# A change to a kernel

A Trainium2 kernel in Tile for eight cores. Each change is traced through the code before it is run; then its result is given, and at the end why.

## The inputs

From the reference program:

~~~python
D_MODEL = 1024
BATCH = 1
SEQ = 1024
DEPTH = 1
CTX_LEN = 256
GRID_W = 64
D_CONV = 1024
CONV_W = 3
N_HEADS = 8
DK = 64
DV = 128
D_MLSTM = N_HEADS * DV
D_FF = 4 * D_MODEL
CHUNK = 128
N_DIR = 2
N_BRANCH = 2
EPS = 1e-6
STATE_SPLITS = (N_HEADS * DK, D_MLSTM, N_DIR * N_HEADS, N_DIR * N_HEADS)
REST_SPLITS = (N_HEADS * DK, D_MLSTM, D_CONV, D_CONV, D_CONV, N_BRANCH * D_MODEL)
COL_SPLITS = STATE_SPLITS + REST_SPLITS
D_IN = sum(COL_SPLITS)
N_STATE_COLS = sum(STATE_SPLITS)
COL_OFFSETS = tuple(np.cumsum(COL_SPLITS)[:-1].tolist())
STATE_OFFSETS = tuple(np.cumsum(STATE_SPLITS)[:-1].tolist())
F_GATE_OFFSET = N_HEADS * DK + D_MLSTM + N_DIR * N_HEADS
kernel_name = "hybrid_conv_mlstm_prefix_dit"
_drawn_inputs = setup_float32
def setup_float32(seed: int = 0) -> dict:
    key = jax.random.key(0)
    ks = jax.random.split(key, 20)
    def nrm(k, shape, s):
        return jax.random.normal(k, shape, jnp.float32) * s
    b_in = nrm(ks[7], (DEPTH, D_IN), 0.02)
    b_in = b_in.at[:, F_GATE_OFFSET:F_GATE_OFFSET + N_DIR * N_HEADS].add(
        jnp.tile(jnp.linspace(3.0, 6.0, N_HEADS), N_DIR))
    return {
        "x": nrm(ks[0], (BATCH, SEQ, D_MODEL), 1.0),
        "c": nrm(ks[1], (BATCH, D_MODEL), 1.0),
        "ctx": nrm(ks[2], (BATCH, CTX_LEN, D_MODEL), 1.0),
        "c_ctx": nrm(ks[3], (D_MODEL,), 1.0),
        "w_mod": nrm(ks[4], (DEPTH, D_MODEL, 6 * D_MODEL), 0.5 * D_MODEL ** -0.5),
        "b_mod": nrm(ks[5], (DEPTH, 6 * D_MODEL), 0.02),
        "norm1_w": 1.0 + nrm(ks[6], (DEPTH, D_MODEL), 0.02),
        "w_in": nrm(ks[8], (DEPTH, D_MODEL, D_IN), D_MODEL ** -0.5),
        "b_in": b_in,
        "conv_w": nrm(ks[9], (DEPTH, CONV_W, D_CONV), 0.5),
        "mlstm_norm_w": 1.0 + nrm(ks[10], (DEPTH, D_MLSTM), 0.02),
        "w_conv_out": nrm(ks[11], (DEPTH, D_CONV, D_MODEL), D_CONV ** -0.5),
        "w_mlstm_out": nrm(ks[12], (DEPTH, D_MLSTM, D_MODEL), D_MLSTM ** -0.5),
        "w_out": nrm(ks[13], (DEPTH, D_MODEL, D_MODEL), D_MODEL ** -0.5),
        "norm2_w": 1.0 + nrm(ks[14], (DEPTH, D_MODEL), 0.02),
        "w_ff1": nrm(ks[15], (DEPTH, D_MODEL, D_FF), D_MODEL ** -0.5),
        "w_ff2": nrm(ks[16], (DEPTH, D_FF, D_MODEL), D_FF ** -0.5),
        "final_norm_w": 1.0 + nrm(ks[17], (D_MODEL,), 0.02),
    }
def setup_float32(seed=0):
    import zlib
    import numpy as np
    out = dict(_drawn_inputs(seed))
    spreads = {}
    factors = {'ctx': 24.792,
     'c_ctx': 27.344,
     'norm1_w': 6.798,
     'mlstm_norm_w': 64.0,
     'norm2_w': 48.784,
     'final_norm_w': 8.045,
     'w_mlstm_out': 3.082}
    for name, (base, spread) in spreads.items():
        noise = np.random.default_rng([zlib.crc32(name.encode()), seed]).standard_normal(out[name].shape)
        drawn = base * np.exp(spread * noise) if base else spread * noise
        out[name] = __import__('jax').numpy.asarray(drawn.astype(out[name].dtype))
    for name, factor in factors.items():
        out[name] = (out[name] * factor).astype(out[name].dtype)
    return out
def setup_inputs():
    return {k: jnp.asarray(v).astype(jnp.bfloat16) for k, v in setup_float32(0).items()}
~~~

## The kernel

This version passes the check below. Parts that the changes do not touch are left out, as marked.

~~~python
from contextlib import ExitStack
from concourse import bass, mybir
from concourse.libnrt import PhysicalAddress, get_dma_mask_from_physical, logical_to_physical_core_id
from concourse.kernels.custom_comms.mesh import tile_mesh_allgather_device, tile_mesh_alltoall_device
F32 = mybir.dt.float32
BF16 = mybir.dt.bfloat16
ACT = mybir.ActivationFunctionType
ALU = mybir.AluOpType
P = 128
T = 1024
D = 1024
KD = 8
# ... lines 13 to 19 stand in the diff
        "conv_w": (None, None, EIGHT),
        "mlstm_norm_w": (None, EIGHT),
    }
def rev(ap):
    return ap[:, ::-1]
def kernel(tc, ins, outs):
    nc = tc.nc
    out = outs[0]
    x, c, ctx, c_ctx = ins["x"][0], ins["c"][:, :], ins["ctx"][0], ins["c_ctx"][:]
    w_mod, b_mod = ins["w_mod"][0], ins["b_mod"][:, :]
    w_in, b_in = ins["w_in"][0], ins["b_in"][:, :]
    pid = nc.partition_id()
    with ExitStack() as es:
# ... lines 33 to 36 left out
        pool = lambda name, bufs=1: es.enter_context(tc.sbuf_pool(name=name, bufs=bufs))
        cst = pool("cst")
        big = pool("big")
        wp = pool("wp", 5)
        rot = pool("rot", 2)
        sm = pool("sm", 2)
        dram = es.enter_context(tc.tile_pool(name="dram", bufs=1, space=bass.MemoryType.DRAM))
        ps_mm = es.enter_context(tc.psum_pool(name="ps_mm", bufs=4))
        ps_tr = es.enter_context(tc.psum_pool(name="ps_tr", bufs=2))
        ps_sm = es.enter_context(tc.psum_pool(name="ps_sm", bufs=2))
        def mmt(shape, dt=F32, name="mm"):
            return ps_mm.tile(shape, dt, name=name, tag="mm")
        def trt(shape, dt=BF16, name="tr"):
            return ps_tr.tile(shape, dt, name=name, tag="tr")
        def smt(shape, dt=F32, name="sm"):
            return ps_sm.tile(shape, dt, name=name, tag="sm")
# ... lines 53 to 71 left out
        wr0 = big.tile([P, KD, 388], BF16, name="wr0", tag="wr0")
        wg = big.tile([P, KD, 32], BF16, name="wg")
        wmrg = big.tile([P, KD, 2, P], BF16, name="wmrg", tag="wmrg")
# ... lines 75 to 77 left out
        load_x(0)
        load_x(1)
        nc.sync.dma_start(out=wr0[:, :, 64:128], in_=wi_v[:, :, bass.ds(pid * 64, 64)])
# ... lines 81 to 100 stand in the diff
                                pattern=[[-1, P]], channel_multiplier=1)
        identb = cst.tile([P, P], BF16, name="identb")
        nc.gpsimd.tensor_copy(out=identb[:], in_=identf[:])
# ... lines 104 to 114 left out
        nc.gpsimd.dma_start(out=vec[0:8, :], in_=ins["norm1_w"][:, :].rearrange("o (k p) -> (o k) p", p=P))
        nc.gpsimd.dma_start(out=vec[8:16, :], in_=ins["norm2_w"][:, :].rearrange("o (k p) -> (o k) p", p=P))
        nc.gpsimd.dma_start(out=vec[16:19, :], in_=ins["conv_w"][0])
        nc.gpsimd.dma_start(out=vec[19:20, :], in_=ins["mlstm_norm_w"][:, :])
        nc.gpsimd.dma_start(out=vec[20:25, :], in_=bi_v[0, 1:6, bass.ds(pid * P, P)])
        nc.gpsimd.dma_start(out=vec[25:29, :], in_=bm_v[0, 2:6, bass.ds(pid * P, P)])
        def rsqrt(dst, ss, n, scale):
            t = sm.tile([P, n], F32, name="rs_t", tag="rs_t")
            nc.gpsimd.tensor_scalar(out=t[:], in0=ss, scalar1=scale, scalar2=EPS, op0=ALU.mult, op1=ALU.add)
            nc.gpsimd.tensor_tensor(out=dst, in0=t[:], in1=halfneg[:, 0:n], op=ALU.pow)
        ps_v = trt([P, 16], BF16, name="ps_v")
# ... lines 126 to 129 left out
        nc.scalar.activation(th[:], ct[:], ACT.Tanh, scale=0.5)
        hv = cst.tile([P, 16], F32, name="hv")
        nc.vector.tensor_scalar(out=hv[:], in0=ct[:], scalar1=0.5, scalar2=None, op0=ALU.mult)
        st = cst.tile([P, 2, KD], BF16, name="st")
        nc.vector.scalar_tensor_tensor(out=st[:].rearrange("p a k -> p (a k)"), in0=th[:], scalar=1.0, in1=hv[:],
                                       op0=ALU.add, op1=ALU.mult)
        ps_m1 = smt([2, 256], name="ps_m1")
        for k in range(KD):
            nc.tensor.matmul(ps_m1[:], lhsT=st[:, :, k], rhs=wmod1[:, k].rearrange("p s d -> p (s d)"),
# ... lines 139 to 143 left out
        tile_mesh_allgather_device(tc, m1r[:], m1s[:], "R a f -> S (R a) f", replica_groups=GROUPS)
        gate_dma = nc.sync.dma_start(out=wg[:], in_=wi_v[:, :, 1536:1568])
        tc.add_manual_dep(gate_dma.ins, m1_last.ins.name, mybir.DependencyInfo(mybir.DependencyClass.Sync, mybir.DependencyReason.DATA))
        nc.sync.dma_start(out=wr0[:, :, 0:64], in_=wi_v[:, :, bass.ds(pid * 64 + 1568, 64)])
        load_x(2)
        load_x(3)
        nc.sync.dma_start(out=wr0[:, :, 260:388], in_=w6[:, :, 0, bass.ds(pid * P, P)])
# ... lines 151 to 154 left out
        for s in range(2):
            nc.sync.dma_start(out=wmrg[:, :, s, :], in_=w6[:, :, 4 + s, bass.ds(pid * P, P)])
        wmod2 = big.tile([P, KD, 4, P], BF16, name="wmod2", tag="wmod2")
        for s in range(4):
            nc.sync.dma_start(out=wmod2[:, :, s, :], in_=wm_v[:, :, 2 + s, bass.ds(pid * P, P)])
        xo = big.tile([P, D], BF16, name="xo")
# ... lines 161 to 167 stand in the diff
        ss = cst.tile([P, 10], F32, name="ss")
        rstd = cst.tile([P, 10], F32, name="rstd")
        def sumsq(i):
            junk = rot.tile([P, D], BF16, name="junk", tag="junk", bufs=1)
            nc.scalar.activation(junk[:], xst[:, i, :], ACT.Square, accum_out=ss[:, i:i + 1])
        def tok_T(i):
            tp = trt([P, KD, P], BF16, name="tp")
            for k in range(KD):
                nc.tensor.transpose(tp[:, k], xst[:, i, k * P:(k + 1) * P], identb[:])
            if i in (5, 8):
                nc.scalar.copy(out=xT[:, :, i * P:(i + 1) * P], in_=tp[:])
# ... lines 179 to 196 left out
        nc.gpsimd.tensor_add(out=negib[:], in0=identf[:, 0:64], in1=identf[:, 64:128])
        nc.gpsimd.tensor_scalar(out=negib[:], in0=negib[:], scalar1=-1.0, scalar2=None, op0=ALU.mult)
# ... lines 199 to 206 left out
        G = cst.tile([P, 2, 2, 32], F32, name="G")
        nc.gpsimd.memset(G[:], 0.0)
        MR = cst.tile([1, 2, 2, 32], F32, name="MR")
# ... lines 210 to 219 stand in the diff
        nc.vector.tensor_copy(out=vt[:], in_=ps_w[:])
        nc.vector.tensor_copy(out=wr0[:, :, 256:260],
                              in_=wg[:].rearrange("p k (g h) -> p k g h", h=8)[:, :, :, bass.ds(pid, 1)].rearrange("p k g h -> p k (g h)"))
        nc.vector.tensor_copy(out=br[:, 256:260],
                              in_=bg[:].rearrange("p (g h) -> p g h", h=8)[:, :, bass.ds(pid, 1)].rearrange("p g h -> p (g h)"))
        nc.vector.tensor_scalar(out=wr0[:, :, 64:128], in0=wr0[:, :, 64:128], scalar1=0.125, scalar2=None, op0=ALU.mult)
        nc.vector.tensor_scalar(out=br[:, 64:128], in0=br[:, 64:128], scalar1=0.125, scalar2=None, op0=ALU.mult)
        ps_mt = smt([P, 2, 16], name="ps_mt")
        for s in range(2):
            nc.tensor.matmul(ps_mt[:, s], lhsT=m1r[:, s * P:(s + 1) * P], rhs=identf[0:16, 0:16], start=True, stop=True)
        modc = cst.tile([P, 2, KD, 2], F32, name="modc")
        nc.vector.tensor_copy(out=modc[:].rearrange("p s k a -> p s (k a)"), in_=ps_mt[:])
        scl = cst.tile([P, 2, KD], F32, name="scl")
        for a in range(2):
            nc.vector.scalar_tensor_tensor(out=scl[:, a], in0=modc[:, 1, :, a], scalar=1.0, in1=vt[:, 0:8],
                                           op0=ALU.add, op1=ALU.mult)
# ... lines 236 to 242 stand in the diff
            nc.vector.tensor_mul(out=gf[:], in0=wr0[:, :, 256:260], in1=scl[:, a, :].unsqueeze(2).to_broadcast([P, KD, 4]))
            nc.vector.tensor_copy(out=dst[:, :, go:go + 4], in_=gf[:])
            nc.vector.tensor_sub(out=dst[:, :, go + 4:go + 8], in0=gf[:], in1=dst[:, :, go:go + 4])
            for k in range(KD):
                nc.vector.tensor_scalar(out=dst[:, k, 0:256 - lo], in0=wr0[:, k, lo:256], scalar1=scl[:, a, k:k + 1], scalar2=None, op0=ALU.mult)
        cb = []
        for a, lo, hi in ((1, 64, 260), (0, 0, 388)):
            pc = mmt([P, 388], name="pcb")
            for k in range(KD):
                nc.tensor.matmul(pc[:, lo:hi], lhsT=shb[:, 0, k, a:a + 1].to_broadcast([P, P]), rhs=wr0[:, k, lo:hi], start=(k == 0), stop=False)
            for k in range(KD):
                nc.tensor.matmul(pc[:, 256:260], lhsT=shb[:, 1, k, a:a + 1].to_broadcast([P, P]), rhs=wr0[:, k, 256:260], start=False, stop=False)
            nc.tensor.matmul(pc[:, lo:hi], lhsT=onesb[:], rhs=br[:, lo:hi], start=False, stop=True)
            t = cst.tile([P, hi - lo], F32, name=f"cb{a}")
            nc.scalar.copy(out=t[:], in_=pc[:, lo:hi])
            cb.insert(0, t)
        cbx, cbc = cb
        for k in range(KD):
            nc.vector.tensor_scalar(out=wx[:, k, 264:392], in0=wr0[:, k, 260:388], scalar1=scl[:, 0, k:k + 1], scalar2=None, op0=ALU.mult)
        graw = cst.tile([P, 10, 8], F32, name="graw")
        to1 = big.tile([P, 8, P], BF16, name="to1")
        def proj_mm(i):
            psA = mmt([P, 392], name="psA")
            for k in range(KD):
                nc.tensor.matmul(psA[:], lhsT=xT[:, k, i * P:(i + 1) * P], rhs=wx[:, k, :], start=(k == 0), stop=(k == 7))
            return psA
        def proj_z(i, psA):
            r = rstd[:, i:i + 1]
            nc.vector.scalar_tensor_tensor(out=zsb[:, i, :, 0:128], in0=psA[:, 0:256].rearrange("p (b c) -> p b c", b=2), scalar=r,
                                           in1=cbx[:, 0:256].rearrange("p (b c) -> p b c", b=2), op0=ALU.mult, op1=ALU.add)
            tt = sm.tile([P, P], F32, name="tt", tag="tt")
            nc.vector.scalar_tensor_tensor(out=tt[:], in0=psA[:, 264:392], scalar=r, in1=cbx[:, 260:388], op0=ALU.mult, op1=ALU.add)
            nc.scalar.activation(to1[:, i - 2, :], tt[:], ACT.Tanh, scale=0.5)
        def proj_in(i):
            if i < 2:
# ... lines 278 to 281 left out
                nc.vector.scalar_tensor_tensor(out=zsb[:, i, 0, 64:128], in0=psA[:, 64:128], scalar=r, in1=cbc[:, 0:64], op0=ALU.mult, op1=ALU.add)
                nc.vector.scalar_tensor_tensor(out=zsb[:, i, 1, 0:128], in0=psA[:, 128:256], scalar=r, in1=cbc[:, 64:192], op0=ALU.mult, op1=ALU.add)
# ... lines 284 to 288 left out
        kqT = big.tile([P, KD, 130], BF16, name="kqT", tag="T2")[:, :, 0:P]
        def q_copy(g):
            nc.gpsimd.tensor_copy(out=zsb[:, 2 + 4 * g:6 + 4 * g, 0, 128:192], in_=zsb[:, 2 + 4 * g:6 + 4 * g, 0, 0:64])
        def qk_T(g):
            tq = trt([P, 2, 4, P], BF16, name="tq")
            for n in range(4):
                nc.tensor.transpose(tq[:, 0, n], zsb[:, 2 + 4 * g + n, 0, 0:128], identb[:])
            for n in range(4):
                nc.tensor.transpose(tq[:, 1, n], zsb[:, 2 + 4 * g + n, 0, 64:192], identb[:])
            nc.vector.tensor_copy(out=qT[0:64, 4 * g:4 * g + 4, :], in_=tq[0:64, 0])
            nc.scalar.copy(out=kqT[:, 4 * g:4 * g + 4, :], in_=tq[:, 1])
# ... lines 300 to 317 left out
        proj_in(6)
        tok_T(8)
# ... lines 320 to 327 stand in the diff
        hc = cst.tile([P, 2], F32, name="hc")
        def wcol(k, s):
            return wcv[:, k, s, :] if s < 3 else wmrg[:, k, s - 3, :]
        def conv_const():
# ... lines 332 to 334 left out
            nc.vector.tensor_add(out=cc3[:], in0=pcc[:], in1=vt[:, 20:25])
            nc.vector.tensor_scalar(out=hc[:], in0=cc3[:, 3:5], scalar1=0.5, scalar2=None, op0=ALU.mult)
        def conv_scale(lo, hi):
            for k in range(lo, hi):
                nc.vector.tensor_scalar(out=wcv[:, k], in0=wcv[:, k], scalar1=scl[:, 0, k:k + 1], scalar2=None, op0=ALU.mult)
        snd_c = big.tile([P, 8, P], BF16, name="snd_c")
        rcv_c = big.tile([P, 8, P], BF16, name="rcv_c")
        snd_m = big.tile([P, 8, 2, P], BF16, name="snd_m")
        rcv_m = big.tile([P, 8, 2, P], BF16, name="rcv_m")
        rB = big.tile([P, 2, 512], F32, name="rB", tag="rB")
        conv_ps = {}
        def rstd_rows(hh):
            pr = mmt([P, 4, P], name="pr")
            for n in range(4):
                for v in range(2):
                    nc.tensor.matmul(pr[:, n], lhsT=rh[:, v, hh * 4 + n:hh * 4 + n + 1].to_broadcast([P, P]), rhs=identb[:],
                                     start=(v == 0), stop=(v == 1))
            nc.scalar.copy(out=rB[:, hh], in_=pr[:].rearrange("p n t -> p (n t)"))
        def conv_mm(hh, s):
            pc = mmt([P, 512], name="pc")
            for k in range(KD):
                nc.tensor.matmul(pc[:], lhsT=wcol(k, s), rhs=xT[:, k, 256 + hh * 512:256 + hh * 512 + 512], start=(k == 0), stop=(k == 7))
            conv_ps[hh, s] = pc
        def conv_ev(hh, s):
            t = rot.tile([P, 512], BF16, name="ct", tag=f"ct{s}")
            nc.vector.tensor_mul(out=t[:], in0=conv_ps[hh, s][:], in1=rB[:, hh])
            conv_ps[hh, s] = t
        def conv_u(hh):
            gcs = rot.tile([P, 512], BF16, name="gcs", tag="gcs", bufs=1)
            nc.scalar.activation(gcs[:], conv_ps[hh, 1][:], ACT.Identity, bias=cc3[:, 1:2])
            u = rot.tile([P, 8, 64], BF16, name="u", tag="u", bufs=1)
            nc.vector.scalar_tensor_tensor(out=u[:].rearrange("p r w -> p (r w)"), in0=conv_ps[hh, 0][:], scalar=cc3[:, 0:1], in1=gcs[:],
                                           op0=ALU.add, op1=ALU.mult)
            conv_ps[hh, 'u'] = u
        def conv_g(hh):
            a2 = rot.tile([P, 8, 64], F32, name="a2", tag="junk", bufs=1)
            nc.scalar.activation(a2[:], conv_ps[hh, 'u'][:], ACT.Copy, scale=vt[:, 17:18])
            gbs = rot.tile([P, 512], BF16, name="gbs", tag="gbs", bufs=1)
            nc.scalar.activation(gbs[:], conv_ps[hh, 2][:], ACT.Identity, bias=cc3[:, 2:3])
            conv_ps[hh, 'g'] = a2, gbs
        def conv_out(hh):
            u, (a2, gbs) = conv_ps[hh, 'u'], conv_ps[hh, 'g']
            nc.vector.scalar_tensor_tensor(out=a2[:, :, 1:64], in0=u[:, :, 0:63], scalar=vt[:, 16:17], in1=a2[:, :, 1:64], op0=ALU.mult, op1=ALU.add)
            nc.vector.scalar_tensor_tensor(out=a2[:, :, 0:63], in0=u[:, :, 1:64], scalar=vt[:, 18:19], in1=a2[:, :, 0:63], op0=ALU.mult, op1=ALU.add)
            nc.gpsimd.tensor_mul(out=snd_c[:, hh * 4:(hh + 1) * 4, :], in0=gbs[:].rearrange("p (s t) -> p s t", t=P),
                                 in1=a2[:].rearrange("p (s r) w -> p s (r w)", s=4))
        def merge_ev(hh, s):
            t = sm.tile([P, 512], BF16, name="mg", tag="mg")
            nc.vector.tensor_mul(out=t[:], in0=conv_ps[hh, 3 + s][:], in1=rB[:, hh])
            nc.scalar.activation(snd_m[:, hh * 4:(hh + 1) * 4, s, :], t[:].rearrange("p (n t) -> p n t", t=P), ACT.Tanh, scale=0.5, bias=hc[:, s:s + 1])
# ... lines 385 to 389 left out
        nc.vector.tensor_mul(out=gs[:], in0=gs[:], in1=rstd[:].unsqueeze(2).to_broadcast([P, 10, 4]))
        for lo, hi, cbt, off in ((0, 2, cbc, 192), (2, 10, cbx, 256)):
            nc.vector.tensor_add(out=G[:].rearrange("p g d i -> p (g d) i")[:, :, lo:hi], in0=gs[:].rearrange("p i g -> p g i")[:, :, lo:hi],
                                 in1=cbt[:, off:off + 4].unsqueeze(2).to_broadcast([P, 4, hi - lo]))
# ... lines 394 to 400 left out
        nc.scalar.activation(ef[:], af[:], ACT.Exp, scale=-1.0)
# ... lines 402 to 406 left out
        nc.gpsimd.tensor_scalar(out=to1[:], in0=to1[:], scalar1=1.0, scalar2=None, op0=ALU.add)
# ... lines 408 to 410 left out
        lf = cst.tile([P, 64], F32, name="lf")
        nc.vector.scalar_tensor_tensor(out=lf[:], in0=fg, scalar=0.0, in1=lf1[:], op0=ALU.min, op1=ALU.subtract)
# ... lines 413 to 420 stand in the diff
        nc.tensor.matmul(ps_g[:, 1], lhsT=ig, rhs=antif[:], start=True, stop=True)
        nc.tensor.matmul(ps_g[:, 2], lhsT=lf[:], rhs=identf[:], start=True, stop=True)
# ... lines 423 to 429 left out
        nc.vector.tensor_tensor_scan(out=abm[:, 1], data0=onesf[:], data1=rows[:, 1], initial=0.0, op0=ALU.mult, op1=ALU.add)
        nc.vector.tensor_sub(out=abm[:, 0], in0=rows[:, 0], in1=abm[:, 1])
        nc.vector.tensor_tensor_scan(out=cm[:], data0=abm[:, 0], data1=abm[:, 0], initial=BIG, op0=ALU.max, op1=ALU.max)
        conv_mm(0, 0)
        qk_T(1)
        ps_c = smt([1, 2, 64], name="ps_c")
        nc.tensor.matmul(ps_c[:, 0], lhsT=cm[:, 127:128], rhs=identf[0:64, 0:64], start=True, stop=True)
        nc.tensor.matmul(ps_c[:, 1], lhsT=abm[:, 1, 127:128], rhs=identf[0:64, 0:64], start=True, stop=True)
# ... lines 438 to 442 left out
        for d in range(2):
            nc.vector.tensor_tensor_scan(out=MP[:, 0, d, 1:11], data0=crow[:, 0, d], data1=crow[:, 1, d],
                                         initial=0.0, op0=ALU.max, op1=ALU.add)
        nc.vector.tensor_sub(out=MP[:, 1, :, 0:10], in0=MP[:, 0, :, 1:11], in1=crow[:, 1])
        nc.vector.tensor_copy(out=MR[:, :, 0, 0:10], in_=MP[:, :, 0, 0:10])
        nc.vector.tensor_copy(out=MR[:, :, 1, 0:2], in_=MP[:, :, 1, 0:2][:, :, ::-1])
# ... lines 449 to 456 stand in the diff
        for d in range(2):
            nc.tensor.matmul(ps_b[:, 128:138], lhsT=hsel[:, d], rhs=dif[:, d], start=(d == 0), stop=(d == 1))
        nc.vector.tensor_scalar(out=abm[:, 2], in0=cm[:], scalar1=ps_b[0:64, 138:139], scalar2=None, op0=ALU.max)
        abt = cst.tile([64, 3, P], F32, name="abt")
        nc.vector.tensor_copy(out=abt[0:32], in_=abm[0:32])
        nc.vector.tensor_copy(out=abt[32:64], in_=abm[32:64, :, ::-1])
# ... lines 463 to 495 stand in the diff
        nc.vector.tensor_sub(out=Ev[:, 1], in0=mbv[:, 0, :, 0:10], in1=cols[:, 2, :, 0:10])
        nc.vector.scalar_tensor_tensor(out=Ev[:, 2], in0=cols[:, 1, :, 0:10], scalar=-1.0, in1=cols[:, 2, :, 0:10], op0=ALU.mult, op1=ALU.subtract)
        nc.vector.tensor_scalar(out=Ev[:, 2], in0=Ev[:, 2], scalar1=88.0, scalar2=None, op0=ALU.min)
        nc.vector.tensor_copy(out=E[:, 60:70], in_=mb[:, 128:138])
# ... lines 500 to 531 stand in the diff
                cc = cp * 2 + n
                nc.tensor.matmul(ps_d[:, n].rearrange("p d t -> p (d t)"), lhsT=identb[:], rhs=mask[:].rearrange("p d t -> p (d t)"), start=True, stop=False)
                for d in range(2):
                    r = d * 32 + cc + 2
                    for v in range(2):
                        nc.tensor.matmul(ps_d[:, n, d], lhsT=negib[:, r:r + 1].to_broadcast([P, P]), rhs=Mb[:, v, :], start=False, stop=(d == 1 and v == 1))
            for n in range(2):
                cc = cp * 2 + n
                for d in range(2):
                    nc.scalar.activation(Dt[:, cc, d], ps_d[:, n, d], ACT.Exp, bias=cols[:, 0, d, cc + 2:cc + 3])
        def dmul(cp):
# ... lines 543 to 568 stand in the diff
        hr = cst.tile([P, 8], F32, name="hr")
        y = big.tile([P, 8, P], BF16, name="y", tag="qs")
        def den(g):
            psd = smt([P, 4, 2], name="psd")
            for n in range(4):
                cc = 4 * g + n
                nc.tensor.matmul(psd[:, n], lhsT=qsT[:, cc], rhs=Cb[:, cc, :, 128], start=True, stop=False)
                for d in range(2):
                    nc.tensor.matmul(psd[:, n, d:d + 1], lhsT=Dt[:, cc, d], rhs=zsb[:, cc + 2, 1, 128:129], start=False, stop=(d == 1))
            dn = sm.tile([P, 4, 2], F32, name="dn", tag="dn")
            nc.vector.scalar_tensor_tensor(out=dn[:], in0=psd[:], scalar=-1.0, in1=EXv[:, 2, :, 4 * g + 2:4 * g + 6].rearrange("p d j -> p j d"),
                                           op0=ALU.mult, op1=ALU.max)
# ... lines 581 to 583 left out
        def hnum(cp):
            ps_n = mmt([P, 2, 2, P], name="ps_n")
            for n in range(2):
                cc = 2 * cp + n
                nc.tensor.matmul(ps_n[:, n], lhsT=qsT[:, cc], rhs=Cb[:, cc, :, 0:128], start=True, stop=False)
                for d in range(2):
                    nc.tensor.matmul(ps_n[:, n, d], lhsT=Dt[:, cc, d], rhs=zsb[:, cc + 2, 1, 0:128], start=False, stop=(d == 1))
            return ps_n
        def hsum(cp, ps_n, dn):
            for n in range(2):
                cc = 2 * cp + n
                hf = sm.tile([P, P], F32, name="hf", tag="hf")
                nc.scalar.mul(out=hf[:], in_=ps_n[:, n, 0], mul=dn[:, cc % 4, 0:1])
                nc.vector.scalar_tensor_tensor(out=hA[:, cc], in0=ps_n[:, n, 1], scalar=dn[:, cc % 4, 1:2], in1=hf[:], op0=ALU.mult, op1=ALU.add)
            for n in range(2):
                cc = 2 * cp + n
                hj = sm.tile([P, P], BF16, name="hj", tag="hj")
                nc.scalar.activation(hj[:], hA[:, cc], ACT.Square, accum_out=hss[:, cc:cc + 1])
        def yfin(g):
            for cc in range(4 * g, 4 * g + 4):
                nc.vector.scalar_tensor_tensor(out=y[:, cc], in0=hA[:, cc], scalar=hr[:, cc:cc + 1], in1=to1[:, cc, :], op0=ALU.mult, op1=ALU.mult)
        def ysend(g):
            ty = trt([P, 4, P], BF16, name="ty")
            for n in range(4):
                nc.tensor.transpose(ty[:, n], y[:, 4 * g + n], identb[:])
            nc.scalar.mul(out=snd_b[:, 4 * g:4 * g + 4, :], in_=ty[:], mul=wnh[:])
# ... lines 610 to 638 stand in the diff
        conv_mm(1, 4)
# ... lines 640 to 655 stand in the diff
                ps = mmt([P, 4, P], name=name)
                for n in range(4):
# ... lines 658 to 664 stand in the diff
        mT = big.tile([P, KD, P], BF16, name="mT", tag="qs")
# ... lines 666 to 677 stand in the diff
        mod2 = cst.tile([P, 16], F32, name="mod2")
        nc.scalar.copy(out=mod2[:], in_=ps_2[:])
        h2T = big.tile([P, KD, 130], BF16, name="h2T", tag="T2")
        nc.gpsimd.tensor_copy(out=h2T[:, :, P:P + 1], in_=mod2[:, 0:8].unsqueeze(2))
        s2 = cst.tile([P, 8], F32, name="s2")
        nc.gpsimd.tensor_scalar(out=s2[:], in0=mod2[:, 8:16], scalar1=1.0, scalar2=None, op0=ALU.add)
        nc.gpsimd.tensor_mul(out=s2[:], in0=s2[:], in1=vt[:, 8:16])
        po = [mmt([P, 512], name="psO") for _ in range(2)]
        for kh in range(2):
# ... lines 687 to 694 stand in the diff
        g1f = g1[:].rearrange("p k d -> p (k d)")
        hv2 = [slice(0, 512), slice(512, 1024)]
        def res_b(hf):
            nc.vector.tensor_add(out=x1b[:, hv2[hf]], in0=x1[:, hv2[hf]], in1=xo[:, hv2[hf]])
        def res_f(hf):
            nc.gpsimd.tensor_add(out=x1[:, hv2[hf]], in0=x1[:, hv2[hf]], in1=xo[:, hv2[hf]])
            junk = rot.tile([P, D], BF16, name="junk", tag="junk", bufs=1)
            nc.scalar.activation(junk[:, 0:512], x1[:, hv2[hf]], ACT.Square, accum_out=s4[:, hf:hf + 1])
        def h2_T(hf):
            t = trt([P, 4, P], BF16, name="th2")
            for k in range(4):
                nc.tensor.transpose(t[:, k], x1b[:, (hf * 4 + k) * P:(hf * 4 + k + 1) * P], identb[:])
            return t
        def h2_ev(hf, t):
            nc.vector.tensor_mul(out=h2T[:, hf * 4:hf * 4 + 4, 0:P], in0=t[:], in1=s2[:, hf * 4:hf * 4 + 4].unsqueeze(2).to_broadcast([P, 4, P]))
        def mul1(hf):
            nc.vector.scalar_tensor_tensor(out=x1[:, hv2[hf]], in0=po[hf][:], scalar=0.5, in1=g1f[:, hv2[hf]], op0=ALU.mult, op1=ALU.mult)
# ... lines 712 to 719 left out
        uT = big.tile([P, 32, P], BF16, name="uT", tag="wmod2")
        pf_ps = {}
        def ff1(t, ks):
            fs = range(3 * t, min(3 * t + 3, 32))
            if t not in pf_ps:
                pf_ps[t] = mmt([P, 3, 129], name="pf")
            for q, f in enumerate(fs):
                for k in ks:
# ... lines 728 to 734 stand in the diff
            pf = pf_ps[t]
            a = relu_buf[:, t % 2, 0:n * P]
            for q in range(n):
                nc.vector.scalar_tensor_tensor(out=a[:, q * P:(q + 1) * P], in0=sigB[:], scalar=cf[:, 3 * t + q:3 * t + q + 1], in1=pf[:, q, 0:P], op0=ALU.mult, op1=ALU.add)
# ... lines 739 to 750 left out
        nc.gpsimd.tensor_scalar(out=sq[:], in0=sq[:], scalar1=1.0 / D, scalar2=EPS, op0=ALU.mult, op1=ALU.add)
        sg = sm.tile([P, 2], F32, name="sg")
        nc.gpsimd.tensor_tensor(out=sg[:], in0=sq[:].to_broadcast([P, 2]), in1=pw[:], op=ALU.pow)
# ... lines 754 to 756 left out
        ps_r = smt([P, P], name="ps_r")
        for v in range(2):
            nc.tensor.matmul(ps_r[:], lhsT=sgh[:, v:v + 1].to_broadcast([P, P]), rhs=identb[:], start=(v == 0), stop=(v == 1))
        sigB = cst.tile([P, P], F32, name="sigB")
        nc.scalar.copy(out=sigB[:], in_=ps_r[:])
# ... lines 762 to 769 left out
        x2 = big.tile([P, D], F32, name="x2", tag="wmrg")
        fin = big.tile([P, D], BF16, name="fin", tag="m2")
        xw = big.tile([P, 1024], F32, name="xw", tag="rB")[:, 0:512]
        for hf in range(2):
            sl = slice(hf * 512, hf * 512 + 512)
            pz = mmt([P, 512], name="pz")
            for kq in range(4):
# ... lines 777 to 783 stand in the diff
            nc.scalar.activation(junk[:, 0:512], x2[:, sl], ACT.Square, accum_out=s4[:, 2 + hf:3 + hf])
            if hf == 0:
# ... lines 786 to 791 left out
        nc.vector.scalar_tensor_tensor(out=fin[:, 512:1024], in0=x2[:, 512:1024], scalar=r3[:], in1=fw[:, 512:1024], op0=ALU.mult, op1=ALU.mult)
        every = big.tile([P, 10, D], BF16, name="every", tag="xT")[:, 0:8]
        out_v = out[0].rearrange("(r p) d -> p r d", p=P)
        with tc.collective(replica_groups=GROUPS, shared_outs=[every], sems=2) as cc:
            phys = [logical_to_physical_core_id(lg, 0, trn_type="TRN2") for lg in range(8)]
            n_in = sum(bin(get_dma_mask_from_physical(p, phys[0])).count("1") for p in phys[1:])
            for arm in tc.SwitchCoreId([ET.Pool], n=512):
                rank = arm.logical % 8
                if rank:
                    src = int(arm) % 128
                    dst = logical_to_physical_core_id(arm.logical - rank, arm.node_id_4, trn_type="TRN2")
                    pa = PhysicalAddress.from_phys(dst, node_id=arm.node_id_4)
                    mask = get_dma_mask_from_physical(src, dst)
                    for n in range(2):
                        cc.remote_dma(every[n * 64:n * 64 + 64, rank, :], fin[n * 64:n * 64 + 64, :], remote_sem=cc.sems[n], pid=pa.pnc, routing_id=pa.rid, dma_engine_mask=mask)
# ... lines 807 to 814 left out
~~~

## The check

Each version is built for the chip and then run in the instruction-level simulator with its race detector on. The run must end, and the outputs must be finite and agree with the reference within bounds. A version can fail by a data race, a semaphore race, a deadlock, NaN or inf, wrong values, a read of memory that it has not written, or a refusal by the build. The simulator fills memory that was never written with NaN and refuses most reads of bytes that still belong to an earlier tile. Tile gives a tile its slot at its first write; tiles of one tag take their slots in the order in which the code first writes them, while other ready work may be reordered; a deadlock over slots is found when the kernel is built.

## Change 1, to the kernel above

~~~diff
--- before.py
+++ after.py
@@ -13,7 +13,6 @@
 EPS = 1e-6
 BIG = -1.0e30
 GROUPS = [list(range(8))]
-NSLOT = 9
 EIGHT = ("core_a", "core_b", "hbm")
 def input_shard_spec():
     return {
@@ -81,20 +80,20 @@
         nc.sync.dma_start(out=wr0[:, :, 128:256], in_=wi_v[:, :, bass.ds(pid * P + 512, P)])
         def kview(w, half):
             return w.rearrange("(k p) n -> p k n", p=P)[:, :, half * 512:(half + 1) * 512]
-        srcs = [kview(ins["w_conv_out"][0], hf) for hf in range(2)]
-        srcs += [kview(ins["w_mlstm_out"][0], hf) for hf in range(2)]
+        srcs = [kview(ins["w_mlstm_out"][0], hf) for hf in range(2)]
+        srcs += [kview(ins["w_conv_out"][0], hf) for hf in range(2)]
         srcs += [kview(ins["w_out"][0], hf) for hf in range(2)]
         srcs += [ins["w_ff1"][0].rearrange("(k p) n -> p k n", p=P)[:, :, nb * 512:(nb + 1) * 512] for nb in range(8)]
         srcs += [ins["w_ff2"][0][kq * 1024:(kq + 1) * 1024, hf * 512:(hf + 1) * 512].rearrange("(k p) n -> p k n", p=P)
                  for hf in range(2) for kq in range(4)]
-        wts = []
-        slots = [wp.tile([P, KD, 512], BF16, name=f"ws{i}", tag=f"ws{i}", bufs=1)[:] for i in range(5)]
-        def stream(n=1):
-            for _ in range(n):
-                if len(wts) < len(srcs):
-                    t = slots[len(wts) % NSLOT]
-                    nc.sync.dma_start(out=t, in_=srcs[len(wts)])
-                    wts.append(t)
+        wts = {}
+        def load(idx, slot):
+            wts[idx] = slot
+            return nc.sync.dma_start(out=slot, in_=srcs[idx])
+        def recycle(idx):
+            nxt = len(wts)
+            if nxt < len(srcs):
+                load(nxt, wts[idx])
         identf = cst.tile([P, P], F32, name="identf")
         nc.gpsimd.memset(identf[:], 0.0)
         nc.gpsimd.affine_select(out=identf[:], in_=identf[:], compare_op=ALU.not_equal, fill=1.0, base=0,
@@ -161,7 +160,8 @@
         nc.sync.dma_start(out=xo[:], in_=x[bass.ds(pid * P, P), :])
         fw = cst.tile([P, D], BF16, name="fw")
         nc.sync.dma_start(out=fw[:], in_=ins["final_norm_w"][:].rearrange("(o d) -> o d", o=1).to_broadcast([P, D]))
-        stream(5)
+        for i in range(5):
+            load(i, wp.tile([P, KD, 512], BF16, name=f"ws{i}", tag=f"ws{i}", bufs=1)[:])
         zsb = big.tile([P, 4096], BF16, name="zsb", tag="zsb")[:, 0:3840].rearrange("p (i b c) -> p i b c", i=10, b=2)
         qT = big.tile([P, 8, P], BF16, name="qT", tag="m2")
         xT = big.tile([P, KD, 1280], BF16, name="xT", tag="xT")
@@ -210,10 +210,10 @@
         nc.gpsimd.memset(MR[:], 0.0)
         MP = cst.tile([1, 2, 2, 12], F32, name="MP")
         nc.gpsimd.memset(MP[:], 0.0)
-        Cb = big.tile([P, 8, 2, 129], BF16, name="Cb")
+        Cb = big.tile([P, 2064], BF16, name="Cb", tag="Cb")[:].rearrange("p (c d v) -> p c d v", c=8, d=2)
         nc.gpsimd.memset(zsb[:, :, 1, 128:129], 1.0)
         nc.gpsimd.memset(qT[64:128], 0.0)
-        nc.gpsimd.memset(Cb[:], 0.0)
+        nc.gpsimd.memset(Cb, 0.0)
         ps_w = trt([P, 29], BF16, name="ps_w")
         nc.tensor.transpose(ps_w[:], vec[:], identb[0:29, 0:29])
         vt = cst.tile([P, 29], F32, name="vt")
@@ -236,7 +236,7 @@
         shb = cst.tile([P, 2, KD, 2], BF16, name="shb")
         nc.vector.tensor_copy(out=shb[:, 0], in_=modc[:, 0])
         nc.vector.tensor_sub(out=shb[:, 1], in0=modc[:, 0], in1=shb[:, 0])
-        wx = big.tile([P, KD, 392], BF16, name="wx")
+        wx = big.tile([P, KD, 512], BF16, name="wx", tag="wx")[:, :, 0:392]
         wc = big.tile([P, KD, 200], BF16, name="wc", tag="wc")
         for a, dst, go, lo in ((1, wc, 192, 64), (0, wx, 256, 0)):
             gf = sm.tile([P, KD, 4], F32, name="gf", tag="gf")
@@ -320,8 +320,8 @@
         proj_in(7)
         tok_T(9)
         wl1 = big.tile([P, 2, KD, 640], BF16, name="wl1", tag="xst")
-        slots += [wl1[:, 0, :, 0:512], wl1[:, 1, :, 0:512]]
-        stream(2)
+        for i in range(2):
+            load(6 + i, wl1[:, i, :, 0:512])
         proj_in(8)
         pcc = smt([P, 5], name="pcc")
         cc3 = cst.tile([P, 5], F32, name="cc3")
@@ -413,8 +413,10 @@
         conv_scale(3, 8)
         rstd_rows(0)
         rstd_rows(1)
-        for k in range(KD):
-            nc.scalar.activation(wmrg[:, k], wmrg[:, k], ACT.Copy, scale=scl[:, 0, k:k + 1])
+        def merge_scale(lo, hi):
+            for k in range(lo, hi):
+                nc.scalar.activation(wmrg[:, k], wmrg[:, k], ACT.Copy, scale=scl[:, 0, k:k + 1])
+        merge_scale(0, 5)
         ig = G[:, 0].rearrange("p d j -> p (d j)")
         ps_g = smt([64, 4, P], name="ps_g")
         nc.tensor.matmul(ps_g[:, 0], lhsT=ig, rhs=identf[:], start=True, stop=True)
@@ -449,8 +451,12 @@
         nc.vector.tensor_copy(out=MR[:, :, 1, 2:10], in_=MP[:, :, 1, 2:10][:, :, ::-1])
         dif = cst.tile([1, 2, 10], F32, name="dif")
         nc.vector.tensor_sub(out=dif[:], in0=MP[:, 0, :, 0:10], in1=MP[:, 1, :, 0:10])
-        conv_mm(0, 1)
-        conv_ev(0, 0)
+        ps_m2 = smt([P, 4], name="ps_m2")
+        for q in range(4):
+            for k in range(KD):
+                nc.tensor.matmul(ps_m2[:, q:q + 1], lhsT=wmod2[:, k, q, :], rhs=st[:, 0, k:k + 1], start=(k == 0), stop=(k == 7))
+        m2c = cst.tile([P, 4], F32, name="m2c")
+        nc.vector.tensor_add(out=m2c[:], in0=ps_m2[:], in1=vt[:, 25:29])
         ps_b = smt([P, 139], name="ps_b")
         nc.tensor.matmul(ps_b[:, 0:128], lhsT=onesf[0:1, :], rhs=MR[:].rearrange("o s d j -> o (s d j)"), start=True, stop=True)
         nc.tensor.matmul(ps_b[0:64, 138:139], lhsT=MR[:, 0].rearrange("o d j -> o (d j)"), rhs=onesf[0:1, 0:1], start=True, stop=True)
@@ -463,33 +469,28 @@
         mb = cst.tile([P, 138], F32, name="mb")
         nc.scalar.copy(out=mb[:], in_=ps_b[:, 0:138])
         mbv = mb[:, 0:128].rearrange("p (s d j) -> p s d j", s=2, d=2)
+        conv_ev(0, 0)
+        ps_s0 = trt([P, 4, P], F32, name="ps_s")
+        ps_s1 = trt([P, 4, P], F32, name="ps_s")
+        for g, ps_s in ((0, ps_s0), (1, ps_s1)):
+            for n in range(4):
+                nc.tensor.matmul(ps_s[:, n], lhsT=kqT[:, 4 * g + n, :], rhs=qT[:, 4 * g + n, :], start=True, stop=True)
+        ps_mr = smt([4, P], name="ps_mr")
+        nc.tensor.matmul(ps_mr[:], lhsT=m2c[:], rhs=identf[:], start=True, stop=True)
+        m2s = cst.tile([4, P], F32, name="m2s")
+        nc.scalar.copy(out=m2s[:], in_=ps_mr[:])
+        m2d = dram.tile([8, 4, P], F32, name="m2d")
         Mr = cst.tile([64, 2, P], F32, name="Mr")
         nc.gpsimd.tensor_copy(out=Mb[0:64, 0], in_=abt[:, 2])
         nc.gpsimd.tensor_sub(out=Mr[:, 0], in0=abt[:, 2], in1=Mb[0:64, 0])
         nc.gpsimd.tensor_copy(out=Mb[0:64, 1], in_=Mr[:, 0])
         nc.gpsimd.tensor_copy(out=Mb[64:128, 0], in_=Mb[0:64, 1])
         nc.gpsimd.tensor_sub(out=Mb[0:64, 1], in0=Mr[:, 0], in1=Mb[0:64, 1])
-        ps_m2 = smt([P, 4], name="ps_m2")
-        for q in range(4):
-            for k in range(KD):
-                nc.tensor.matmul(ps_m2[:, q:q + 1], lhsT=wmod2[:, k, q, :], rhs=st[:, 0, k:k + 1], start=(k == 0), stop=(k == 7))
-        m2c = cst.tile([P, 4], F32, name="m2c")
-        nc.vector.tensor_add(out=m2c[:], in0=ps_m2[:], in1=vt[:, 25:29])
-        conv_mm(0, 2)
-        ps_mr = smt([4, P], name="ps_mr")
-        nc.tensor.matmul(ps_mr[:], lhsT=m2c[:], rhs=identf[:], start=True, stop=True)
-        m2s = cst.tile([4, P], F32, name="m2s")
-        nc.scalar.copy(out=m2s[:], in_=ps_mr[:])
-        m2d = dram.tile([8, 4, P], F32, name="m2d")
-        tile_mesh_allgather_device(tc, m2d[:].rearrange("r s p -> (r s) p"), m2s[:], "R a f -> S (R a) f", replica_groups=GROUPS)
-        conv_ev(0, 1)
-        conv_u(0)
         ps_k = smt([P, 3, 64], name="ps_k")
         for q in range(3):
             nc.tensor.matmul(ps_k[:, q], lhsT=abt[:, q], rhs=identf[0:64, 0:64], start=True, stop=True)
         cols = cst.tile([P, 3, 2, 32], F32, name="cols")
         nc.scalar.copy(out=cols[:].rearrange("p q d j -> p q (d j)"), in_=ps_k[:])
-        conv_ev(0, 2)
         E = cst.tile([P, 70], F32, name="E")
         Ev = E[:, 0:60].rearrange("p (q d j) -> p q d j", q=3, d=2)
         nc.vector.tensor_sub(out=Ev[:, 0], in0=cols[:, 0, :, 0:10], in1=mbv[:, 1, :, 0:10])
@@ -500,32 +501,37 @@
         EX = cst.tile([P, 70], F32, name="EX")
         nc.scalar.activation(EX[:], E[:], ACT.Exp)
         EXv = EX[:, 0:60].rearrange("p (q d j) -> p q d j", q=3, d=2)
-        conv_g(0)
-        ps_s0 = trt([P, 4, P], F32, name="ps_s")
-        ps_s1 = trt([P, 4, P], F32, name="ps_s")
-        for g, ps_s in ((0, ps_s0), (1, ps_s1)):
-            for n in range(4):
-                nc.tensor.matmul(ps_s[:, n], lhsT=kqT[:, 4 * g + n, :], rhs=qT[:, 4 * g + n, :], start=True, stop=True)
-        conv_mm(1, 0)
         kw = big.tile([P, 1600], BF16, name="kw", tag="wc")[:, 0:1280].rearrange("p (i d k) -> p i d k", i=10, d=2)
         for lo, hi in ((0, 5), (5, 10)):
             nc.vector.tensor_mul(out=kw[:, lo:hi], in0=zsb[:, lo:hi, 0, 64:128].unsqueeze(2).to_broadcast([P, hi - lo, 2, 64]),
                                  in1=EXv[:, 0, :, lo:hi].rearrange("p d j -> p j d").unsqueeze(3).to_broadcast([P, hi - lo, 2, 64]))
         qs = big.tile([P, 8, 2, 64], BF16, name="qs", tag="qs")
-        nc.vector.tensor_mul(out=qs[:], in0=zsb[:, 2:10, 0, 0:64].unsqueeze(2).to_broadcast([P, 8, 2, 64]),
+        nc.gpsimd.tensor_mul(out=qs[:], in0=zsb[:, 2:10, 0, 0:64].unsqueeze(2).to_broadcast([P, 8, 2, 64]),
                              in1=EXv[:, 1, :, 2:10].rearrange("p d j -> p j d").unsqueeze(3).to_broadcast([P, 8, 2, 64]))
-        conv_out(0)
-        U = big.tile([P, 1552], F32, name="U", tag="wr0")[:, 0:1290].rearrange("p (j v) -> p j v", v=129)
-        for i0, n in ((0, 2), (2, 3), (8, 2), (5, 3)):
-            ps_u = smt([P, 3, 129], name="ps_u")
-            for q in range(n):
-                nc.tensor.matmul(ps_u[:, q], lhsT=kw[:, i0 + q].rearrange("p d k -> p (d k)"), rhs=zsb[:, i0 + q, 1, 0:129], start=True, stop=True)
-            nc.scalar.copy(out=U[0:64, i0:i0 + n, :], in_=ps_u[0:64, 0:n])
-            p1 = 0 if i0 == 0 else 12 - i0 - n
-            nc.scalar.copy(out=U[64:128, p1:p1 + n, :][:, ::-1, :], in_=ps_u[64:128, 0:n])
         wnh = cst.tile([P, 1], F32, name="wnh")
         nc.gpsimd.tensor_scalar(out=wnh[:], in0=vt[:, 19:20], scalar1=0.5, scalar2=None, op0=ALU.mult)
+        tile_mesh_allgather_device(tc, m2d[:].rearrange("r s p -> (r s) p"), m2s[:], "R a f -> S (R a) f", replica_groups=GROUPS)
+        m2r = cst.tile([16, P], F32, name="m2r")
+        nc.sync.dma_start(out=m2r[0:8, :], in_=m2d[:, 1, :])
+        nc.sync.dma_start(out=m2r[8:16, :], in_=m2d[:, 2, :])
+        load(5, big.tile([P, KD, 512], BF16, name="ws5", tag="wmod2")[:])
+        load(8, big.tile([P, KD, 512], BF16, name="ws8", tag="wx")[:])
+        conv_mm(0, 1)
+        conv_mm(0, 2)
+        conv_ev(0, 1)
+        U = big.tile([P, 1552], F32, name="U", tag="wr0")[:, 0:1161].rearrange("p (j v) -> p j v", v=129)
         Dt = big.tile([P, 8, 2, P], BF16, name="Dt", tag="wmod1")
+        pu = {}
+        def upd(g):
+            pu[g] = smt([P, 3, 129], name="ps_u")
+            for q in range(3):
+                j = 3 * g + q
+                jb = 1 - j if j < 2 else 11 - j
+                nc.tensor.matmul(pu[g][0:64, q], lhsT=kw[:, j, 0, :], rhs=zsb[:, j, 1, 0:129], start=True, stop=True)
+                nc.tensor.matmul(pu[g][64:128, q], lhsT=kw[:, jb, 1, :], rhs=zsb[:, jb, 1, 0:129], start=True, stop=True)
+        def states(lo, hi):
+            for j in range(lo, hi):
+                nc.vector.scalar_tensor_tensor(out=U[:, j], in0=U[:, j - 1], scalar=EX[:, 60 + j:61 + j], in1=pu[j // 3][:, j % 3], op0=ALU.mult, op1=ALU.add)
         def dmat(cp):
             ps_d = mmt([P, 2, 2, P], name="ps_d")
             for n in range(2):
@@ -543,26 +549,32 @@
             ps_s = (ps_s0, ps_s1)[cp // 2]
             nc.vector.tensor_mul(out=Dt[:, 2 * cp:2 * cp + 2], in0=Dt[:, 2 * cp:2 * cp + 2],
                                  in1=ps_s[:, 2 * (cp % 2):2 * (cp % 2) + 2].unsqueeze(2).to_broadcast([P, 2, 2, P]))
+        upd(0)
+        upd(1)
         dmat(0)
-        conv_ev(1, 0)
-        conv_mm(1, 1)
-        for j in range(1, 9):
-            nc.vector.scalar_tensor_tensor(out=U[:, j], in0=U[:, j - 1], scalar=EX[:, 60 + j:61 + j], in1=U[:, j], op0=ALU.mult, op1=ALU.add)
-        nc.gpsimd.tensor_copy(out=Cb[0:64, :, 0, :], in_=U[0:64, 1:9, :])
-        nc.vector.tensor_copy(out=Cb[64:128, :, 1, :], in_=U[64:128, 1:9, :][:, ::-1, :])
+        nc.vector.tensor_copy(out=U[:, 0], in_=pu[0][:, 0])
+        states(1, 5)
+        nc.scalar.copy(out=Cb[0:64, 0:4, 0, :], in_=U[0:64, 1:5, :])
+        nc.scalar.copy(out=Cb[64:128, 4:8, 1, :], in_=U[64:128, 1:5, :][:, ::-1, :])
+        upd(2)
+        conv_mm(1, 0)
+        states(5, 9)
+        nc.scalar.copy(out=Cb[0:64, 4:8, 0, :], in_=U[0:64, 5:9, :])
+        nc.vector.tensor_copy(out=Cb[64:128, 0:4, 1, :], in_=U[64:128, 5:9, :][:, ::-1, :])
+        conv_ev(0, 2)
         tqs = smt([P, 8, P], BF16, name="tqs")
         for cc in range(8):
             nc.tensor.transpose(tqs[:, cc], qs[:, cc].rearrange("p d k -> p (d k)"), identb[:])
         qsT = big.tile([P, 8, P], BF16, name="qsT")
+        dmat(1)
+        dmul(0)
         nc.vector.tensor_copy(out=qsT[:], in_=tqs[:])
-        dmul(0)
-        dmat(1)
+        dmat(2)
         dmul(1)
-        conv_ev(1, 1)
-        dmat(2)
-        dmul(2)
         dmat(3)
-        snd_b = big.tile([P, 8, P], BF16, name="snd_b")
+        merge_scale(5, 8)
+        conv_ev(1, 0)
+        snd_b = big.tile([P, KD, 130], BF16, name="snd_b", tag="T2")[:, :, 0:P]
         rcv_b = big.tile([P, 8, P], BF16, name="rcv_b")
         hA = big.tile([P, 1552], F32, name="hA", tag="wr0")[:, 0:1024].rearrange("p (c d) -> p c d", d=P)
         hss = cst.tile([P, 8], F32, name="hss")
@@ -610,29 +622,38 @@
         dn0 = den(0)
         n0 = hnum(0)
         n1 = hnum(1)
+        conv_mm(1, 1)
         hsum(0, n0, dn0)
+        dmul(2)
+        hsum(1, n1, dn0)
         dmul(3)
-        hsum(1, n1, dn0)
         rsqrt(hr[:, 0:4], hss[:, 0:4], 4, 1.0 / P)
-        conv_mm(1, 2)
-        conv_u(1)
         dn1 = den(1)
         n2 = hnum(2)
         n3 = hnum(3)
-        conv_ev(1, 2)
+        conv_mm(1, 2)
+        conv_u(0)
+        yfin(0)
         hsum(2, n2, dn1)
-        yfin(0)
         hsum(3, n3, dn1)
         rsqrt(hr[:, 4:8], hss[:, 4:8], 4, 1.0 / P)
+        ysend(0)
+        conv_ev(1, 1)
+        conv_g(0)
         conv_mm(0, 3)
+        yfin(1)
+        conv_out(0)
+        conv_u(1)
+        ysend(1)
+        tile_mesh_alltoall_device(tc, rcv_b[:], snd_b[:], replica_groups=GROUPS)
+        g2 = big.tile([P, 1032], F32, name="g2", tag="Cb")[:, 0:1024].rearrange("p (k d) -> p k d", d=P)
+        nc.sync.dma_start(out=g2, in_=m2d[:, 3, :].unsqueeze(0).to_broadcast([P, KD, P]))
+        load(9, big.tile([P, KD, 512], BF16, name="ws9", tag="zsb")[:])
+        conv_ev(1, 2)
+        conv_mm(0, 4)
         conv_g(1)
-        ysend(0)
-        yfin(1)
         conv_out(1)
-        conv_mm(0, 4)
-        ysend(1)
         tile_mesh_alltoall_device(tc, rcv_c[:], snd_c[:], replica_groups=GROUPS)
-        tile_mesh_alltoall_device(tc, rcv_b[:], snd_b[:], replica_groups=GROUPS)
         merge_ev(0, 0)
         conv_mm(1, 3)
         merge_ev(0, 1)
@@ -640,16 +661,14 @@
         merge_ev(1, 0)
         merge_ev(1, 1)
         tile_mesh_alltoall_device(tc, rcv_m[:].rearrange("p r s d -> p r (s d)"), snd_m[:].rearrange("p r s d -> p r (s d)"), replica_groups=GROUPS)
+        tick = cst.tile([P, 1], BF16, name="tick")
+        arrived = nc.gpsimd.tensor_copy(out=tick[:], in_=rcv_m[:, 0, 0, 0:1])
         g1 = big.tile([P, KD, P], F32, name="g1", tag="wmrg")
-        nc.sync.dma_start(out=g1[:], in_=m2d[:, 0, :].unsqueeze(0).to_broadcast([P, KD, P]))
-        m2r = cst.tile([16, P], F32, name="m2r")
-        nc.sync.dma_start(out=m2r[0:8, :], in_=m2d[:, 1, :])
-        nc.sync.dma_start(out=m2r[8:16, :], in_=m2d[:, 2, :])
-        g2 = big.tile([P, 2 * KD, P], F32, name="g2", tag="zsb")[:, 0:KD]
-        nc.sync.dma_start(out=g2, in_=m2d[:, 3, :].unsqueeze(0).to_broadcast([P, KD, P]))
+        first = nc.sync.dma_start(out=g1[:], in_=m2d[:, 0, :].unsqueeze(0).to_broadcast([P, KD, P]))
+        tc.add_manual_dep(first.ins, arrived.ins.name, mybir.DependencyInfo(mybir.DependencyClass.Sync, mybir.DependencyReason.DATA))
         wl2 = big.tile([P, 2, KD, 640], BF16, name="wl2", tag="xT")
-        slots += [wl2[:, 0, :, 0:512], wl2[:, 1, :, 0:512]]
-        stream(2)
+        for i in range(2):
+            load(10 + i, wl2[:, i, :, 0:512])
         def projT(src, w0, name):
             pss = []
             for half in range(2):
@@ -658,7 +677,7 @@
                     for k in range(KD):
                         nc.tensor.matmul(ps[:, n], lhsT=wts[w0 + half][:, k, n * P:(n + 1) * P], rhs=src[:, k, :], start=(k == 0), stop=(k == 7))
                 pss.append(ps)
-                stream()
+                recycle(w0 + half)
             return pss
         ma = big.tile([P, 12, P], F32, name="ma", tag="wcv")[:, 0:8]
         mbt = big.tile([P, 1552], F32, name="mbt", tag="wr0")[:, 0:1024].rearrange("p (r d) -> p r d", d=P)
@@ -666,12 +685,12 @@
         def gate(dst, hf, s, ps):
             nc.vector.scalar_tensor_tensor(out=dst[:, hf * 4:hf * 4 + 4, :], in0=rcv_m[:, hf * 4:hf * 4 + 4, s, :], scalar=1.0, in1=ps[:],
                                            op0=ALU.add, op1=ALU.mult)
-        pa = projT(rcv_c, 0, "psY")
-        pb = projT(rcv_b, 2, "psY")
+        pb = projT(rcv_b, 0, "psY")
+        pa = projT(rcv_c, 2, "psY")
         for hf in range(2):
             sl = slice(hf * 4, hf * 4 + 4)
+            gate(mbt, hf, 1, pb[hf])
             gate(ma, hf, 0, pa[hf])
-            gate(mbt, hf, 1, pb[hf])
             nc.vector.tensor_add(out=mT[:, sl], in0=ma[:, sl], in1=mbt[:, sl])
         ps_2 = smt([P, 16], name="ps_2")
         nc.tensor.matmul(ps_2[:], lhsT=m2r[:], rhs=identf[0:16, 0:16], start=True, stop=True)
@@ -687,8 +706,8 @@
             for hf in range(2):
                 for k in range(kh * 4, kh * 4 + 4):
                     nc.tensor.matmul(po[hf][:], lhsT=mT[:, k, :], rhs=wts[4 + hf][:, k, :], start=(k == 0), stop=(k == 7))
-                if kh:
-                    stream()
+                if kh and hf == 0:
+                    recycle(4)
         x1 = big.tile([P, D], F32, name="x1", tag="wmod1")
         x1b = big.tile([P, D], BF16, name="x1b", tag="m2")
         s4 = cst.tile([P, 4], F32, name="s4")
@@ -728,7 +747,7 @@
                     nc.tensor.matmul(pf_ps[t][:, q], lhsT=wts[6 + f // 4][:, k, (f % 4) * P:(f % 4 + 1) * P], rhs=h2T[:, k, 0:129],
                                      start=(q == 0 and k == 0), stop=(q == len(fs) - 1 and k == 7))
                 if 7 in ks and f % 4 == 3:
-                    stream()
+                    recycle(6 + f // 4)
         relu_buf = big.tile([P, 2, 512], F32, name="relu_buf", tag="rB")
         def ff1_ev(t):
             n = min(3, 32 - 3 * t)
@@ -777,7 +796,6 @@
                 for k in range(KD):
                     nc.tensor.matmul(pz[:], lhsT=uT[:, kq * 8 + k, :], rhs=wts[14 + hf * 4 + kq][:, k, :], start=(kq == 0 and k == 0),
                                      stop=(kq == 3 and k == 7))
-                stream()
             nc.vector.scalar_tensor_tensor(out=x2[:, sl], in0=pz[:], scalar=sg[:, 1:2], in1=g2.rearrange("p k d -> p (k d)")[:, sl], op0=ALU.mult, op1=ALU.mult)
             nc.vector.tensor_add(out=x2[:, sl], in0=x2[:, sl], in1=x1[:, sl])
             junk = rot.tile([P, D], BF16, name="junk", tag="junk", bufs=1)
~~~

### Trace

1. Hunks in order.
   - NSLOT goes.
   - `srcs` puts `w_mlstm_out` at 0,1 and `w_conv_out` at 2,3. `stream` becomes `load`/`recycle` on a dict.
   - Slots: ws0-4 in `wp`, 6,7 in wl1 (tag xst), 5 in tag wmod2, 8 in tag wx, 9 in tag zsb, 10,11 in wl2 (tag xT).
   - `Cb` becomes a view of [P,2064]; `wx` widens to 512.
   - `merge_scale` is split 0-5 and 5-8.
   - `ps_m2` and the `ps_s` scores move earlier; `ps_mr` moves relative to `ps_b`; the m2 allgather moves later.
   - `qs` moves to Pool.
   - `upd`/`states` replace the U evacuation.
   - The dmat/dmul/conv order changes; `snd_b` goes to tag T2.
   - The alltoall of b precedes that of c.
   - `g2` goes to tag Cb; `tick` and a manual dependency are new.
   - `projT` order is swapped; recycle points change.

2. Weight indices. Does every `wts[i]` exist before it is read, with the right content? Loads run 0-4, then 6,7, then 5, 8, 9, 10, 11, so `len(wts)` is 12 at the first `recycle`. `projT(rcv_b, 0)` recycles 0 and 1, which load 12 and 13. `projT(rcv_c, 2)` loads 14 and 15. The po loop has `if kh and hf == 0: recycle(4)`, which loads 16. In ff1, f=3 gives `recycle(6)` and loads 17; 7 to 10 load 18 to 21. At 11, nxt=22 equals len(srcs)=2+2+2+8+8, so nothing more loads. ff1 reads 6..13 and pz reads 14..21, all present. `srcs[14+hf*4+kq]` matches its comprehension order. b uses 0,1 (mlstm) with gate column 1, and c uses 2,3 with gate column 0, as before.

3. Recycling into live slots. The slot of 5 is never recycled, which matters because `uT` takes tag wmod2; uT's first write follows the po reads of `wts[5]`. Slot 4 is recycled after kh=1, hf=0, its last read. In ff1 the recycle stands where `stream()` stood, after k=7 of the last f of a block.

4. Tag reuse. wmod2 is 8·4·128·2 = 8192 B, and ws5 is 8·512·2 = 8192. Its last reader, the `ps_m2` loop, now stands before `load(5`. wx at 512 is 8192, equal to ws8. zsb is 4096·2 = 8192, equal to ws9; its last readers, `hnum(3)` and `den(1)`, precede `load(9`. Cb is 2064·2 = 4128 and g2 is 1032·4 = 4128; Cb's last readers are also hnum(3) and den(1), before the g2 DMA. The printed `proj_in` calls stand far above `load(8`; the call for chunk 9 is not printed, but `gs` combines all ten chunks above it.

5. T2. First writes run kqT (qk_T), snd_b (`ysend(0)`), h2T (after ps_2). kqT is last read by the `ps_s` matmuls, now earlier. snd_b is read by the alltoall, before h2T's first copy. The view has row step 130 and width 128; columns 128:130 are not sent. The inside of the alltoall helper is not printed; it already accepts views, as `snd_m` is passed rearranged. Nothing printed fails here.

6. Space. wx grows by 1920 B, `snd_b` no longer takes its own 2048 B, and tick adds 2 B plus padding. The other swaps are equal in size, so the total does not grow.

7. States. For j=0..8, jb is 1,0,9,8,7,6,5,4,3. The old reversed copies put chunk 1 at 0, chunk 0 at 1, and chunks 2,3,4 at 9,8,7, the same map. U now has 9·129 = 1161 columns; index 9 was never used. `states` takes in0 from SBUF and in1 from PSUM, so one PSUM input. U[0] is copied before `states(1, 5)`.
   Cb: rows 0:64, chunks 0:4 take U 1..4. Rows 64:128, chunk 4 takes U[4] and chunk 7 takes U[1]; the later copies give chunk 0 U[8]. The old reversal gave c ← U[8-c], which agrees. The other halves remain memset zero.

8. Could the split matmuls erase one another in one bank? `pu[g][0:64, q]` writes quadrants 0,1 and `pu[g][64:128, q]` quadrants 2,3. The Trainium skill's PSUM page states that a first matmul clears bits, not data, over the bank and the written quadrants. Each region here is a single start-stop matmul, so the sums remain. Start partition 64 is a legal column tile. 3·129·4 = 1548 B fits a bank, and all 128 partitions are written.

9. `sm` PSUM tag, two slots. In order: ps_m2, ps_b, ps_mr, ps_k, pu0, pu1, pu2, tqs, psd. pu0 is last read at j=2, inside `states(1, 5)`, before `upd(2)`. pu1 is last read at j=5, before tqs. ps_b is released by the mb copy before ps_k. `tqs` is asked for as [P,8,P] in BF16, 2048 B, which is one bank; that line is unchanged, so nothing new follows from it.

10. `mm`, four slots. c01,c02 live; `conv_ev(0, 1)` leaves c02; d0 comes and goes; c10 joins; `conv_ev(0, 2)` leaves c10. d1-d3 pass; `conv_ev(1, 0)` empties it. n0,n1,c11 make three. hsum releases n0,n1. n2,n3,c12 with c11 make exactly four, released by hsum(2), hsum(3) and `conv_ev(1, 1)` before c03. Then c12,c03; c12 goes before c04. pb and pa make four, released by gates before po. No cycle arises.

11. `tr`, two slots: both ps_s tiles hold them until dmul(1) and dmul(3). `ysend(0)`, the next trt request, stands after dmul(3).

12. rot single buffers: u(0), a2(0) and gbs(0) are last read in `conv_out(0)`. u(1) follows in `conv_u(1)`, a2(1) and gbs(1) in `conv_g(1)`. gcs(0) is consumed in conv_u(0). Each conv_u or conv_g finds its evacuated SBUF tiles: conv_ev(1,1) before conv_u(1), conv_ev(1,2) before conv_g(1).

13. dmul pairs: dmat(cp) precedes dmul(cp) for each cp; den(0), hnum(0) and hnum(1) follow dmul(0) and dmul(1), while den(1) follows dmul(3). `merge_scale(5, 8)` precedes `conv_mm(0, 3)`, the first scaled read of wmrg in print.

14. Pool operands: qs multiplies a bf16 SBUF view by an fp32 SBUF view; conv_out's Pool multiply already mixes these dtypes. tick reads SBUF rcv_m.

15. Does `first` waiting on `arrived` close a cycle? `arrived` waits for the m alltoall, whose send reads what merge_ev writes; g1 feeds nothing before it. The m2r and g2 DMAs read m2d after the gather is issued, and Tile tracks those accesses. No loop.

16. Nothing found fails. The riskiest new access is the T2 view of `snd_b`, closed by `ysend(0)` standing after the last kqT read and h2T's write standing after the alltoall. The forecast is a pass, with doubt left only for the unprinted collective helper and hidden lines.

Verdict before the run: it passes the check (chance of passing: 87 in 100).

### Result

The version passed the check.

## Why change 1 passed

A near version deadlocked:

~~~text
concourse.bass_interp.DeadlockException: Deadlock detected!
Tile u_1215 (needed by I-1216, InstTensorScalarPtr from kernel.py::366) is waiting for a slot of tag 'u' (without tag= or offset=, a tile's tag is its name) of pool 'rot' (bufs=1); all of that tag's slots are held by u_1163.
If the tiles on a line above must be live at the same time, raise bufs= for their tag or give some of them another tag.
Core 0, ins I-1217, InstTensorScalarPtr from kernel.py::616 deadlocked waiting for instruction I-1216, InstTensorScalarPtr from kernel.py::366 to start in instruction I-1217
[cut]
~~~

From that version to this one:

~~~diff
--- before.py
+++ after.py
@@ -642,6 +642,7 @@
         conv_g(0)
         conv_mm(0, 3)
+        yfin(1)
+        conv_out(0)
         conv_u(1)
-        yfin(1)
         ysend(1)
         tile_mesh_alltoall_device(tc, rcv_b[:], snd_b[:], replica_groups=GROUPS)
@@ -650,5 +651,4 @@
         load(9, big.tile([P, KD, 512], BF16, name="ws9", tag="zsb")[:])
         conv_ev(1, 2)
-        conv_out(0)
         conv_mm(0, 4)
         conv_g(1)
~~~

The tightest place is the single slot of tag `u`: `u = rot.tile([P, 8, 64], BF16, name="u", tag="u", bufs=1)`. `conv_u(0)` fills it, and the two Vector instructions of `conv_out(0)` are its last readers. `conv_u(1)` needs the slot again.

The rule comes from the code and the message: with one buffer, where one engine issues both in the written order, the last reader of the old tile must be written ahead of the first write of the new one. Here `conv_out(0)` stands before `conv_u(1)`, so the slot is free.

The near version has `conv_u(1)` first and `conv_out(0)` only after `conv_ev(1, 2)`. Its message names the pair: u_1215, needed by I-1216, waits while u_1163 holds the slot. By the order of the lines u_1163 is likely the tile of `conv_u(0)`. I-1217 waits for I-1216 to start; it is likely the first Vector instruction of `yfin(1)`, which stood directly after `conv_u(1)`. The readers that would free u_1163 came later still.

The same order guards `a2` (tag `junk`) and `gbs`, also single-buffered: `conv_g(1)` follows `conv_out(0)`. The kernel before the change also has `conv_out(0)` ahead of any reuse, in its own place after `qs`. A chip run is not run.

The trace in hindsight. The forecast was right. Step 12 decided it: "u(0), a2(0) and gbs(0) are last read in `conv_out(0)`", with u(1) following in `conv_u(1)`. That is the order that the near version lacks.

No step that the verdict rests on is false. Step 1 says that `ps_mr` moves relative to `ps_b`, but it follows `ps_b` in both versions; `ps_m2` is the tile that now precedes `ps_b`, as the order in step 9 has it.

Step 16 ranked the `snd_b` view in tag T2 as riskiest; the near version broke at the slot of step 12 instead. Step 5 left open the unprinted alltoall helper. The pass settles that it builds and runs in the simulator. Step 4 rested partly on an unprinted call for the last chunk.

To carry over. When stages of two halves are interleaved anew, check for each single-buffered tag that the last reader of the first half's tile is written before the call that first writes the second half's tile.
